# A change to a kernel

A Trainium2 kernel in raw Bass. Each change is traced through the code before it is run; then its result is given, and at the end why.

## The inputs

From the reference program:

~~~python
D_MODEL = 1024
BATCH = 1
SEQ = 256
DEPTH = 1
D_MIX = D_MODEL
ATTN_WIDTH = D_MIX // 2
CONV_WIDTH = D_MIX - ATTN_WIDTH
N_HEADS = 8
HEAD_DIM = ATTN_WIDTH // N_HEADS
CONV_KERNEL = 31
MOBA_BLOCK = 256
MOBA_TOPK = 3
Q_CHUNK = 64
ROPE_THETA = 10000.0
D_FF = -(-8 * D_MODEL // (3 * 256)) * 256
EPS = 1e-6
D_IN = 3 * ATTN_WIDTH + 2 * CONV_WIDTH
DEPTH_2 = 2
CHUNK = 64
Q_BLOCK = 128
N_MIXERS = 2
N_HEADS_2 = 16
HEAD_DIM_2 = 64
D_ATT = N_HEADS_2 * HEAD_DIM_2
SSM_GROUP = 16
D_SSM = D_MODEL
N_GROUPS = D_SSM // SSM_GROUP
STATE = 64
_FF_RAW = -(-8 * D_MODEL // 3)
D_FF_2 = -(-_FF_RAW // 256) * 256
N_FOX = (DEPTH_2 + 1) // 2
N_S5 = DEPTH_2 // 2
DT_MIN = 1e-3
DT_MAX = 1e-1
_drawn_inputs = setup_inputs
def setup_inputs(seed=0):
    out = dict(first_inputs(seed))
    for name, value in second_inputs(seed + 1).items():
        if name != "x":
            out[name + "_2"] = value
    return out
def setup_inputs(seed=0):
    import zlib
    import numpy as np
    out = dict(_drawn_inputs(seed))
    spreads = {}
    factors = {'norm1_g': 3.243,
     'glu_b': 3.31,
     'q_norm_g': 8.0,
     'k_norm_g': 8.0,
     'conv_ln_g': 3.288,
     'conv_ln_b': 3.356,
     'norm2_g': 2.704,
     'fox_q_gain_2': 4.9,
     'fox_k_gain_2': 4.862,
     's5_lam_re_2': 200.0,
     'mix_post_gain_2': 12.055,
     'ffn_pre_gain_2': 7.476,
     'ffn_post_gain_2': 42.208,
     's5_log_dt_2': 54.784,
     's5_lam_im_2': 50.032,
     's5_b_re_2': 64.0,
     's5_b_im_2': 64.0,
     's5_c_re_2': 64.0,
     's5_c_im_2': 64.0}
    for name, (base, spread) in spreads.items():
        noise = np.random.default_rng([zlib.crc32(name.encode()), seed]).standard_normal(out[name].shape)
        drawn = base * np.exp(spread * noise) if base else spread * noise
        out[name] = jnp.asarray(drawn.astype(out[name].dtype))
    for name, factor in factors.items():
        out[name] = (out[name] * factor).astype(out[name].dtype)
    return out
~~~

## The kernel

This version passes the check below. Parts that the changes do not touch are left out, as marked.

~~~python
import math
from contextlib import ExitStack
import numpy as np
import concourse.bass as bass
from concourse import mybir
F32 = mybir.dt.float32
F32R = mybir.dt.float32r
BF16 = mybir.dt.bfloat16
ACT = mybir.ActivationFunctionType
ALU = mybir.AluOpType
AX = mybir.AxisListType
P = 128
TOK = 256
RT = TOK // P
D = 1024
KT = D // P
DFF = 2816
FT = DFF // P
FP = FT // 2
EPS = 1e-6
HD = 64
H1 = 8
H2 = 16
AW = H1 * HD
# ... lines 25 to 30 stand in the diff
T = 8
NCH = TOK // T
GB = 4
NBLK = NG // GB
UNIT = 2048
RAW = 4
RING = 2
NEG = -3.0e38
NORMS = ("n1", "q", "k", "ln", "f1", "fp", "blk0", "blk1", "blk2", "blk3", "pm0", "f2", "pf0", "s", "pm1", "f3", "pf1")
NORM_COUNTS = {st: 1 if st in ("q", "k", "ln") or st[:3] == "blk" else RT for st in NORMS}
class Program:
    def __init__(self, nc, ctx, io):
        self.nc, self.ctx, self.io = nc, ctx, io
        self.sems = {}
        self.plan_units()
        self.place()
    KINDS = {
        "nat_ready": (("n1", "ao", "f1", "fp", "fo", "f2", "s", "f3"), 2),
        "transposed": (("n1", "ao", "f1", "fp", "fo", "f2", "s", "f3"), 8),
# ... lines 50 to 60 left out
        "probs": (("a1", "a2"), {"a1": 2 * H1, "a2": 2 * H2}), "max": (("a1", "a2"), {"a1": 2 * H1, "a2": 2 * H2}),
        "scores": (("a1", "a2"), {"a1": H1, "a2": H2}), "turned": (("a1", "a2"), {"a1": H1, "a2": H2}),
        "pt": (("a1", "a2"), {"a1": H1, "a2": H2}), "out": (("a1", "a2"), {"a1": H1, "a2": H2}),
        "heads_in": (("a1", "a2"), {"a1": H1, "a2": H2}), "heads_out": (("a1", "a2"), {"a1": H1, "a2": H2}),
    }
    def resolve(self, name):
# ... lines 67 to 71 left out
        if kind in ("transposed", "high_ready", "act_ready"):
            counts["ao"] = KT // 2
        return "all_" + kind, sum(counts[s] for s in stages[:stages.index(stage)])
    def sem(self, name):
        shared, _ = self.resolve(name)
        if shared not in self.sems:
            self.sems[shared] = self.ctx.enter_context(self.nc.semaphore(shared))
        return self.sems[shared]
    def past(self, name, value):
        return self.sem(name), self.resolve(name)[1] + value
    def plan_units(self):
        io = self.io
        self.units = []
        self.first = {}
# ... lines 86 to 114 left out
        fox = io["fox_w_in_2"][0]
        for name, c0 in (("fox", D), ("q0", 0), ("v0", 2 * D), ("k1", D + 512), ("q1", 512), ("v1", 2 * D + 512),
                         ("g0", 3 * D), ("g1", 3 * D + 512)):
            half_k(name, fox, c0, 1)
# ... lines 119 to 124 left out
    def place(self):
# ... lines 126 to 128 left out
        def at(name, shape, dt, offset):
            return nc.alloc_sbuf_tensor_at(name, shape, dt, offset=offset)
        def fixed(name, shape, dt):
            nonlocal cur
            t = at(name, shape, dt, cur)
            self.where[name] = cur
            cur += (int(np.prod(shape[1:])) * (2 if dt == BF16 else 4) + 31) // 32 * 32
            return t
        self.where = {}
        self.x = fixed("x_res", [P, RT, D], F32)
        self.nat = fixed("nat", [P, RT, D], F32)
        self.actH = fixed("actH", [P, KT, TOK], F32R)
        self.actL = fixed("actL", [P, KT, TOK], F32R)
# ... lines 142 to 163 left out
        self.nmax, self.rsum, self.rinv = (fixed(n, [P, RT, H2], F32) for n in ("nmax", "rsum", "rinv"))
        R0 = cur
        class Pen:
            def __init__(s, base, top=end):
                s.cur, s.top = base, top
            def __call__(s, name, shape, dt=F32):
                t = at(name, shape, dt, s.cur)
                self.where[name] = s.cur
# ... lines 172 to 195 left out
        pen = Pen(self.where["postgain0"], self.where["postgain0"] + 8192)
        self.lamdt = pen("s5_lamdt", [P, 3, NG])
        self.small = {n: self.lamdt[:, i] for i, n in enumerate(("LR", "LI", "ldt"))}
# ... lines 199 to 202 left out
        self.hpad = pen("hpad", [P, 4, TAPS - 1 + TOK])
        self.cacc = pen("cacc", [P, 4, TOK])
        self.csig = pen("csig", [P, 4, TOK])
        self.qn, self.kn = pen("qn", [P, RT, AW]), pen("kn", [P, RT, AW])
        self.vn = pen("vn", [P, RT, AW])
        self.qt, self.kt1 = pen("qt1", [HD, H1, TOK]), pen("kt1", [HD, H1, TOK])
# ... lines 209 to 211 left out
        self.ctmp = pen("ctmp", [P, TOK])
        self.dtaps = at("dtaps", [P, 2 * TAPG, P], F32, self.where["nat"])
        self.sq1 = at("sq1", [P, RT, AW], F32, self.where["csig"])
        self.csq = at("csq", [P, 4, TOK], F32, self.where["csig"])
        self.rope = at("rope", [P, RT, 2, HD], F32, self.where["pt1"] + 2048)
        self.diag = at("diag", [P, 2 * P], F32, self.where["p1"])
        self.rtmp = at("rtmp", [P, AW], F32, self.where["p1"])
        self.rtmp2 = at("rtmp2", [P, AW], F32, self.where["pt1"])
        pen = Pen(R0, P0)
        self.gH, self.gL = pen("gH", [P, FT, TOK], F32R), pen("gL", [P, FT, TOK], F32R)
        self.sg = pen("sg", [P, 2 * TOK])
        self.prod = pen("prod", [P, 2 * TOK])
        pen = Pen(R0)
        AUG = HD + 2
        self.qa, self.ka = pen("qa", [P, RT, H2, AUG]), pen("ka", [P, RT, H2, AUG])
        self.va = pen("va", [P, RT, D])
        self.ga = pen("ga", [P, RT, D])
        self.qt2, self.kt2 = pen("qt2", [AUG, H2, TOK]), pen("kt2", [AUG, H2, TOK])
        self.p2, self.pt2 = pen("p2", [P, 2, 384]), pen("pt2", [P, 2, 384])
        self.sq2 = pen("sq2", [P, RT, 512])
        self.wf = pen("wf", [P, KT, H2])
# ... lines 233 to 238 stand in the diff
        self.Uall = pen("Uall", [P, 16, 4, NCH])
        self.CT, self.ST = pen("CT", [P, NG, NCH]), pen("ST", [P, NG, NCH])
        d0 = pen.cur
        self.D0 = pen("D0", [P, NG, NCH])
        self.X33 = at("X33", [P, NG, NCH + 1], F32, d0)
        self.uT = self.nat[:].rearrange("p h (t j c) -> p h t j c", t=T, j=4)
        self.TTab = at("TTab", [P, NG, P], F32, R0)
        self.sgT, self.yoT = (at(n, [P, KT, TOK], F32, R0 + 8192 * i) for i, n in enumerate(("sgT", "yoT")))
        self.yoH, self.yoL = (at(n, [P, KT, TOK], F32R, R0 + 8192 * i) for i, n in ((2, "yoH"), (3, "yoL")))
        self.ygT = at("ygT", [P, KT, TOK], F32, self.where["Uall"])
        self.V = at("Vst", [P, NG, NCH], F32, self.where["actH"])
        self.W = at("Wst", [P, NG, NCH], F32, self.where["actL"])
        self.Ur = at("Ur", [P, 16, T, SC], F32, self.where["actL"])
        self.Vc = at("Vc", [P, 16, P], F32, self.where["actL"])
        self.Ysb = at("Ysb", [P, T, 16, SC], F32, self.where["CT"])
        self.ctmp1 = at("ctmp1", [P, NG, 16], F32, self.where["Uall"])
        self.ctmp2 = at("ctmp2", [P, NG, 16], F32, self.where["Uall"] + 4096)
        self.ps = ctx.enter_context(nc.psum_tensor("ps", [P, 8, 512], F32))
# ... lines 257 to 269 left out
    def split_high(self, act, n0, it=0):
        n = n0 + 4 * it
        act.wait_ge(self.landed[n0 % RAW], 16 * (n0 // RAW + 1) + 16 * it)
        if n0 >= RING:
            act.wait_ge(self.used, n - RING + 1)
        act.activation(self.whi[:, n0 % RING, :], self.wraw[:, n0 % RAW, :], ACT.Copy).then_inc(self.hi_done, 1)
    def split_low(self, dve, n0, it=0):
        n = n0 + 4 * it
        dve.wait_ge(self.hi_done, n + 1)
        dve.tensor_tensor(self.wlo[:, n0 % RING, :], self.wraw[:, n0 % RAW, :],
                          self.whi[:, n0 % RING, :].bitcast(F32), ALU.subtract).then_inc(self.lo_done, 1)
    def mm_features(self, pe, n0, bank, it=0, ready=None, order=range(KT)):
        pe.wait_ge(self.lo_done, n0 + 4 * it + 1)
        s = n0 % RING
        for f in range(2):
            out = self.ps[:, bank, f * TOK:(f + 1) * TOK]
            for i, k in enumerate(order):
# ... lines 287 to 290 left out
                pe.matmul(out, wh, self.actH[:, k, :], start=(i == 0), stop=False)
                pe.matmul(out, wh, self.actL[:, k, :], start=False, stop=False)
                last = pe.matmul(out, wl, self.actH[:, k, :], start=False, stop=(i == KT - 1))
        last.then_inc(self.used, 1)
    def mm_quarter(self, pe, n0, banks, half, k, ready=None):
        if k == 0:
            pe.wait_ge(self.lo_done, n0 + 1)
        s = n0 % RING
        ka = 4 * half + k
        if ready is not None:
            pe.wait_ge(*self.past(ready, ka + 1))
        wh, wl = self.whi[:, s, k * 512:(k + 1) * 512], self.wlo[:, s, k * 512:(k + 1) * 512]
        for r in range(RT):
            out = self.ps[:, banks[r], :]
            xh, xl = self.actH[:, ka, r * P:(r + 1) * P], self.actL[:, ka, r * P:(r + 1) * P]
            pe.matmul(out, xh, wh, start=(ka == 0), stop=False)
            pe.matmul(out, xh, wl, start=False, stop=False)
            last = pe.matmul(out, xl, wh, start=False, stop=(ka == KT - 1))
        if k == 3:
            last.then_inc(self.used, 1)
    def mm_half_k(self, pe, n0, banks, half, ready=None):
        for k in range(4):
            self.mm_quarter(pe, n0, banks, half, k, ready)
    def mm_k_pair(self, pe, n0, base, xh, xl, k0, kn, waits=(), step=1, first=None):
# ... lines 315 to 318 left out
        for k, r in order:
# ... lines 320 to 322 left out
            h, l = xh[:, k0 + k, r * P:(r + 1) * P], xl[:, k0 + k, r * P:(r + 1) * P]
# ... lines 324 to 335 left out
    def tp_spot(self, kt, banks):
        b, h = banks[kt % len(banks)], kt // len(banks)
        return self.ps[:, b, h * TOK:(h + 1) * TOK]
    def keep_warm(self, pe, bank, count=WARM):
        for _ in range(count):
            pe.matmul(self.ps[:, bank, :].rearrange("p (a b) -> p a b", a=4), self.identb[:],
                      self.identb[:].unsqueeze(1).to_broadcast([P, 4, P]), start=True, stop=True)
    def pe_turn(self, pe, st, banks, n=KT, scaled=True):
        def one(kt, r):
            out = self.tp_spot(kt, banks)[:, r * P:(r + 1) * P]
# ... lines 346 to 349 left out
        early = len(banks) if scaled else 0
# ... lines 351 to 356 left out
        for kt in range(early, n):
            if kt >= len(banks):
                pe.wait_ge(*self.past(st + "_act_ready", kt - len(banks) + 1))
# ... lines 360 to 362 left out
    def act_turn(self, act, st, banks, n=KT, gain=None):
        for kt in range(n):
            act.wait_ge(*self.past(st + "_transposed", kt + 1))
            g = 1.0 if gain is None else self.vec[:, gain + kt:gain + kt + 1]
            act.activation(self.actH[:, kt, :], self.tp_spot(kt, banks), ACT.Copy, scale=g)\
               .then_inc(self.sem(st + "_high_ready"), 1)
    def dve_turn(self, dve, st, banks, n=KT, gain=None):
        for kt in range(n):
            dve.wait_ge(*self.past(st + "_high_ready", kt + 1))
            hi = self.actH[:, kt, :].bitcast(F32)
            if gain is None:
                i = dve.tensor_tensor(self.actL[:, kt, :], self.tp_spot(kt, banks), hi, ALU.subtract)
            else:
                i = dve.scalar_tensor_tensor(self.actL[:, kt, :], self.tp_spot(kt, banks),
                                             self.vec[:, gain + kt:gain + kt + 1], hi, ALU.mult, ALU.subtract)
# ... lines 378 to 389 left out
    def pool_rstd(self, pool, st, mean_of, ready, cols=None):
        for i, c in enumerate((slice(0, 1), slice(1, 2)) if cols is None else (slice(0, cols),)):
# ... lines 392 to 425 left out
    def act_pair(self, act, st, n0, a, f0, it=0, f_step=0):
# ... lines 427 to 431 left out
        self.split_high(act, n0 + 2, it)
        self.split_high(act, n0 + 3, it)
# ... lines 434 to 437 left out
    def dve_pair(self, dve, st, n0, a, f0, it=0, f_step=0):
        f = f0 + f_step * it
        self.split_low(dve, n0 + 2, it)
# ... lines 441 to 446 left out
        self.split_low(dve, n0 + 3, it)
# ... lines 448 to 450 left out
        dve.tensor_tensor(lo, self.prod[:].rearrange("p (a b) -> p a b", a=2), hi.bitcast(F32), ALU.subtract)\
# ... lines 452 to 461 left out
    def pe_ffn(self, pe, st, a, prep=False):
# ... lines 463 to 469 left out
        for i in range(FT // 2):
            if i == 0:
                pe.wait_ge(*self.past(act_ready, KT))
# ... lines 473 to 477 left out
    def act_ffn(self, act, st, a, prep=False):
# ... lines 479 to 482 left out
        for i in range(FT // 2):
            if n + i + 2 < len(self.units) and i < FT // 2 - 1:
                self.split_high(act, n + i + 2)
            if prep and i % 2 == 1:
                self.act_prep(act, a, FP + i // 2)
    def dve_ffn(self, dve, st, a):
# ... lines 489 to 491 left out
        for i in range(FT // 2 - 1):
            if n + i + 2 < len(self.units):
                self.split_low(dve, n + i + 2)
# ... lines 495 to 621 left out
    def pe_heads(self, pe, st, src, heads, ready, value, banks, first_fill):
        pe.wait_ge(*self.past(ready, value))
        w = src.shape[-1]
        for f in range((heads[1] - heads[0]) // 2):
# ... lines 626 to 628 left out
            for i in range(2):
                for r in range(RT):
                    c = (2 * i + r) * P
                    last = pe.transpose(self.ps[0:w, banks[n % 2], c:c + P], src[:, r, heads[0] + 2 * f + i, :],
                                        self.ident[:])
            last.then_inc(self.sem(st + "_heads_in"), 1)
    def act_heads(self, act, st, dst, heads, banks, first_fill):
        w = dst.shape[0]
        for f in range((heads[1] - heads[0]) // 2):
# ... lines 638 to 640 left out
            act.activation(dst[:, h:h + 2, :], self.ps[0:w, banks[n % 2], :].rearrange("p (h t) -> p h t", h=2),
# ... lines 642 to 644 left out
        self.eng, self.sem, self.n = eng, sem, 0
# ... lines 646 to 649 left out
    def wait(self, n=None):
# ... lines 651 to 672 left out
def cmul(c, pool, out, x, y, tmp, shape):
# ... lines 674 to 680 left out
    c.step(pool.tensor_tensor(orr, orr, t1, ALU.subtract))
# ... lines 682 to 702 left out
def pool_s5_scalars(m, c, pool):
# ... lines 704 to 713 left out
    c(ts(s["k"], s["k"], ROUND, None, ALU.subtract))
    for i, part in enumerate((PI_A, PI_B, PI_C)):
        c(ts(s["t"], s["k"], part, None, ALU.mult))
        c(tt(s["thr"], s["th"] if i == 0 else s["thr"], s["t"], ALU.subtract))
# ... lines 718 to 722 left out
def pool_s5_growth(m, c, pool):
# ... lines 724 to 728 left out
    c.step(ts(s["eb"], s["eb"], 1.0, None, ALU.subtract))
# ... lines 730 to 732 left out
    c(tt(s["eb"], s["eb"], s["em"], ALU.subtract))
# ... lines 734 to 743 left out
    c(tt(s["nre"], s["nre"], s["sh"], ALU.subtract))
    for out, (a, b), (d, e), op in (("zr", ("nre", "LR"), ("ai", "LI"), ALU.add),
                                    ("zi", ("ai", "LR"), ("nre", "LI"), ALU.subtract)):
# ... lines 747 to 750 left out
def pool_s5_inputs(m, c, pool):
# ... lines 752 to 755 left out
    for out, a, b, op in ((m.BB1, re, im, ALU.subtract), (m.BB2, im, re, ALU.add)):
# ... lines 757 to 771 left out
def pool_s5_phases(m, c, pool):
# ... lines 773 to 775 left out
    while n < T:
# ... lines 777 to 781 left out
        c.step(pool.tensor_tensor(cr, t[0], t[1], ALU.subtract))
# ... lines 783 to 796 left out
def build(nc, io, out):
    with ExitStack() as ctx:
        m = Program(nc, ctx, io)
        sem, ps, first = m.sem, m.ps, m.first
# ... lines 801 to 804 left out
        def _(sp):
            for r in range(RT):
                sp.dma_start(m.x[:, r, :], X_IN[r * P:(r + 1) * P, :]).then_inc(sem(f"x_in{r}"), 16)
            def ffn(st, wg, wu):
                n = first[st + ".up"]
                def pair(n0, c, it):
                    for i, w in enumerate((wg, wu)):
# ... lines 812 to 839 left out
        def _(pool):
# ... lines 841 to 860 left out
            def conv(k0, k1):
                acc = m.cacc[:, 2, :]
                for k in range(k0, k1):
                    w = m.taps[:, 4 * k + 2:4 * k + 3].to_broadcast([P, TOK])
                    src, out = m.hpad[:, 2, k:k + TOK], acc if k == 0 else m.ctmp[:]
                    c(pool.tensor_tensor(out, src, w, ALU.mult))
                    if k == 0:
                        c(pool.tensor_tensor(acc, acc, m.vec[:, DWB + 2:DWB + 3].to_broadcast([P, TOK]), ALU.add))
# ... lines 869 to 897 left out
            for i, (t, g) in enumerate(((m.ka, 3), (m.qa, 2), (m.ka, 3), (m.qa, 2))):
# ... lines 899 to 913 left out
            for j in range(4):
                pool.wait_ge(*m.past("zs_done", j + 1))
                g = slice(16 * j, 16 * j + 16)
                pool.tensor_tensor(m.W[:, g, :], m.W[:, g, :], m.CT[:, g, :], ALU.mult).then_inc(sem("zc"), 1)
            m.pool_rstd(pool, "pm1", D, "pm1_squares")
            m.pool_rstd(pool, "f3", D, "f3_squares")
            m.pool_rstd(pool, "pf1", D, "pf1_squares")
        @block.tensor
        def _(pe):
            idn = m.ident
            pe.wait_ge(*m.past("consts", 1))
            m.keep_warm(pe, 7, 8)
            m.pe_turn(pe, "n1", (4, 5, 6, 7, 2, 3))
            for i in range(4):
                m.mm_features(pe, first["u"] + i, i, ready="n1_act_ready" if i == 0 else None)
            for name, banks in (("q", (4, 5)), ("k", (6, 7)), ("v", (0, 1))):
                if name == "v":
                    pe.wait_ge(*m.past("glu", 4))
# ... lines 932 to 937 stand in the diff
            pe.wait_ge(*m.past("v_out", 2))
            def conv_and_norm(i):
                h, part = divmod(i, 3)
                if h < 4:
                    for k in range(TAPG * h + 3 * part, min(TAPG * h + 3 * part + 3, TAPG * h + TAPG, TAPS)):
                        if k % TAPG == 0:
                            pe.wait_ge(*m.past("dtaps_ready", h + 1))
                        last = pe.matmul(ps[:, 2, 0:TOK], m.dtaps[:, k % (2 * TAPG), :], m.hpad[:, 3, k:k + TOK],
                                         start=(k == 0), stop=(k == TAPS - 1))
                    if part == 2:
                        last.then_inc(sem("conv_tensor"), 1)
                elif (h, part) == (5, 0):
                    pe.wait_ge(*m.past("conv_done", 1))
                    pe.wait_ge(*m.past("conv_pool", 1))
                    for j in range(4):
                        last = pe.matmul(ps[:, 3, 0:TOK], m.ones[:], m.cacc[:, j, :], start=(j == 0), stop=(j == 3))
                    last.then_inc(sem("ln_sum"), 1)
                elif (h, part) == (7, 0):
                    pe.wait_ge(*m.past("ln_sq", 1))
                    for r in range(RT):
                        for j in range(4):
                            last = pe.matmul(ps[:, 3, r:r + 1], m.csq[:, j, r * P:(r + 1) * P], m.ones[:, 0:1],
                                             start=(j == 0), stop=(j == 3))
# ... lines 961 to 966 stand in the diff
            m.mm_k_pair(pe, n, 4, m.actH, m.actL, 0, KT, ao)
            pe.wait_ge(*m.past("ln_diag", 2))
            pe.matmul(ps[:, 3, 0:TOK], m.ones[:], m.diag[:], start=True, stop=True).then_inc(sem("ln_spread"), 1)
            m.mm_k_pair(pe, n + 1, 4, m.actH, m.actL, 2, KT, (("ao_act_ready", 3),))
            m.mm_k_pair(pe, n + 2, 4, m.actH, m.actL, 4, KT, (("conv_low", 1),))
            m.mm_k_pair(pe, n + 3, 4, m.actH, m.actL, 6, KT, (("conv_low", 3),), first="o1_first")
            m.keep_warm(pe, 3, 8)
            m.pe_turn(pe, "f1", (0, 1, 2, 3, 6, 7))
# ... lines 975 to 997 stand in the diff
                    pe.matmul(ps[:, 1, H2:2 * H2], m.ones[:], lf[:, 0, :], start=True, stop=False)
                    pe.matmul(ps[:, 1, H2:2 * H2], m.tri[:], lf[:, 1, :], start=False, stop=True)\
                      .then_inc(sem("csum"), 1)
            pe.wait_ge(*m.past("c_cols", 4))
            m.pe_heads(pe, "a2", m.ka, (0, 8), "gained", 2, (2, 3), 0)
            m.pe_heads(pe, "a2", m.qa, (0, 8), "gained", 4, (2, 3), 4)
            pe.wait_ge(*m.past("a2_heads_out", 8))
            pe.wait_ge(*m.past("fox_out", 6))
            def others_a(i):
                if i in (8, 16):
                    pe.wait_ge(*m.past("fox_out", 6 + i // 4))
                m.mm_quarter(pe, n + 6 + i // 4, (6, 7), i // 4 % 2, i % 4)
            m.pe_attention(pe, "a2", (0, 8), m.qt2, m.kt2, m.va, m.p2, m.pt2, (0, 1), (2, 3),
                           lambda r, h: ps[:, 4 + r, h * HD:(h + 1) * HD], others_a)
            pe.wait_ge(*m.past("a2_pt", 8))
            m.pe_heads(pe, "a2", m.ka, (8, 16), "gained", 6, (2, 3), 8)
            m.pe_heads(pe, "a2", m.qa, (8, 16), "gained", 8, (2, 3), 12)
            pe.wait_ge(*m.past("a2_heads_out", 16))
            pe.wait_ge(*m.past("fox_out", 12))
            def others_b(i):
                i -= 24
                if i % 3 == 2:
                    return
                i = i // 3 * 2 + i % 3
                if i == 0:
                    pe.wait_ge(*m.past("half_out", 2))
                if i == 8:
                    pe.wait_ge(*m.past("fox_out", 14))
# ... lines 1026 to 1031 stand in the diff
                            (("fo_act_ready", 2 * i + 1),), first="o2_first" if i == 3 else None)
            m.keep_warm(pe, 3)
            m.pe_turn(pe, "f2", (0, 1, 2, 3, 6, 7))
            m.pe_ffn(pe, "f2", 4)
            m.keep_warm(pe, 7)
            m.pe_turn(pe, "s", (4, 5, 6, 7, 2, 3))
            for i in range(4):
                m.mm_features(pe, first["s"] + i, i, ready="s_act_ready" if i == 0 else None)
            pe.wait_ge(*m.past("ut_a", 2))
            pe.wait_ge(*m.past("ut_d", 2))
            for h in range(2):
                for t in range(T):
                    i = T * h + t
                    last = pe.transpose(ps[:, 4 + i // 4, (i % 4) * P:(i % 4 + 1) * P],
                                        m.uT[:, h, t, :, :].rearrange("p j c -> p (j c)"), idn[:])
                    if i % 4 == 3:
                        last.then_inc(sem("u_chunked"), 1)
            for q in range(16):
                if q % 8 == 0:
                    pe.wait_ge(*m.past("ur_a", q // 8 + 1))
                    pe.wait_ge(*m.past("ur_d", q // 8 + 1))
                last = pe.transpose(ps[:, q // 4, (q % 4) * P:(q % 4 + 1) * P],
                                    m.Ur[:, q, :, :].rearrange("p t c -> p (t c)"), idn[:])
# ... lines 1055 to 1060 left out
                for j in range(4):
                    last = pe.matmul(ps[32 * j:32 * j + 32, 4 + q // 4, (q % 4) * P:(q % 4 + 1) * P],
                                     m.Uall[:, q, j, :], m.RTab[:, 16 * j + q, :], start=True, stop=True)
                if q % 4 == 3:
                    last.then_inc(sem("v_done"), 1)
            for q in range(16):
                if q % 4 == 0:
                    pe.wait_ge(*m.past("vc_a" if q % 8 == 0 else "vc_d", q // 8 + 1))
                last = pe.transpose(ps[:, q // 4, (q % 4) * P:(q % 4 + 1) * P], m.Vc[:, q, :], idn[:])
                if q % 4 == 3:
                    last.then_inc(sem("v_turned"), 1)
            def swap(j, src, bank, ready, value, done):
                pe.wait_ge(*m.past(ready, value))
                pe.matmul(ps[:, bank, :], m.swap[:],
                          src[:, 16 * j:16 * j + 16, :].rearrange("p g c -> p (g c)"), start=True, stop=True)\
                  .then_inc(sem(done), 1)
            pe.wait_ge(*m.past("vo_a", 2))
            for j in range(4):
# ... lines 1079 to 1084 stand in the diff
            for q in range(16):
                for j in range(4):
                    o = ps[32 * j:32 * j + 32, q // 4, (q % 4) * P:(q % 4 + 1) * P]
                    pe.matmul(o, m.Uall[:, q, j, :], m.TTab[:, 16 * j + q, :], start=True, stop=False)
                    last = pe.matmul(o, m.X33[:, 16 * j + q, 0:NCH], m.OTab[:, 16 * j + q, :], start=False, stop=True)
                if q % 4 == 3:
                    last.then_inc(sem("y_done"), 1)
            for h in range(2):
                pe.wait_ge(*m.past("y_out_a", h + 1))
                pe.wait_ge(*m.past("y_out_d", h + 1))
                for t in range(T):
                    i = T * h + t
                    last = pe.transpose(ps[:, 4 + i // 4, (i % 4) * P:(i % 4 + 1) * P],
                                        m.Ysb[:, t, 8 * h:8 * h + 8, :].rearrange("p q c -> p (q c)"), idn[:])
                last.then_inc(sem("y_turned"), 1)
            for i in range(4):
                m.mm_features(pe, first["glu"] + i, i, ready="yg_act_ready" if i == 0 else None,
                              order=Y_ORDER)
            for i in range(4):
                m.mm_k_pair(pe, first["o3"] + i, 4, m.yoH, m.yoL, 2 * i, KT, (("yo_low", i + 1),), step=0,
                            first="o3_first" if i == 3 else None)
            m.keep_warm(pe, 3)
# ... lines 1107 to 1109 left out
        def _(act):
# ... lines 1111 to 1115 left out
            m.split_high(act, 0)
            act.wait_ge(*m.past("vectors_in", 16))
            m.act_turn(act, "n1", (4, 5, 6, 7, 2, 3), gain=N1)
            m.split_high(act, 1)
# ... lines 1120 to 1126 left out
            m.split_high(act, 2)
            m.split_high(act, 3)
            m.split_high(act, 4)
            for j in range(4):
                act.wait_ge(m.used, first["u"] + 3 + j // 2)
                act.activation(m.csig[:, j, :], ps[:, 2 + j // 2, (j % 2) * TOK:(j % 2 + 1) * TOK], ACT.Sigmoid,
                               bias=m.vec[:, GLUB + 4 + j:GLUB + 5 + j]).then_inc(sem("sig"), 1)
            m.split_high(act, 5)
            m.split_high(act, 6)
            m.split_high(act, 7)
            def head_squares(st, banks, unit, sq):
                act.wait_ge(m.used, unit)
                for r in range(RT):
                    act.activation(sq[:, r, :], ps[:, banks[r], :], ACT.Square).then_inc(sem(st + "_sq"), 1)
# ... lines 1141 to 1150 left out
            m.split_high(act, 8)
# ... lines 1152 to 1157 left out
            act.wait_ge(*m.past("n1_transposed", KT))
            tap_diagonals(0)
            m.split_high(act, 9)
            act.wait_ge(*m.past("q_head_sums", 1))
            head_squares("k", (6, 7), first["k"] + 2, m.sq1)
            m.split_high(act, 10)
            m.split_high(act, 11)
# ... lines 1165 to 1182 left out
            m.split_high(act, 12)
            act.wait_ge(*m.past("ln_second", 1))
            act.wait_ge(*m.past("ln_normed", 1))
            def cv_high(j):
                act.wait_ge(*m.past("cv_silu", j + 1))
                act.activation(m.actH[:, 4 + j, :], m.csq[:, j, :], ACT.Copy).then_inc(sem("cv_high"), 1)
# ... lines 1189 to 1193 left out
            cv_high(3)
            m.split_high(act, 13)
            m.split_high(act, 14)
            for r in range(RT):
                m.act_squares(act, "f1", m.x[:, r, :], r, *m.past("f1_x_ready", r + 1))
            m.act_turn(act, "f1", (0, 1, 2, 3, 6, 7), gain=N2)
            m.split_high(act, 15)
            m.act_ffn(act, "f1", 4, prep=True)
            for r in range(RT):
                m.act_squares(act, "fp", m.x[:, r, :], r, *m.past("fp_x_ready", r + 1))
            for i in range(2):
                act.wait_ge(*m.past(f"prep_stored{i}", 48 * (NBLK // 2) + 1))
            act.dma_start(m.wf[:], io["fox_w_in_2"][0][:, 4 * D:4 * D + H2].rearrange("(k p) c -> p k c", p=P))\
               .then_inc(sem("wf_in"), 16)
            act.dma_start(m.fb[:], io["fox_b_f_2"].to_broadcast([P, H2])).then_inc(sem("fb_in"), 16)
            act.dma_start(m.gb[0][:], io["mix_post_gain_2"][0:1, :].to_broadcast([P, D])).then_inc(sem("gain0_in"), 16)
            act.dma_start(m.gb[1][:], io["ffn_post_gain_2"][0:1, :].to_broadcast([P, D])).then_inc(sem("gain1_in"), 16)
            m.act_turn(act, "fp", (0, 1, 2, 3, 4, 5), gain=MIXPRE)
# ... lines 1212 to 1217 stand in the diff
            act.activation(m.fl[:, 3], m.fl[:, 2], ACT.Ln, bias=1.0).then_inc(sem("f_ln"), 1)
            n = first["fox"]
            def block_out(i, banks):
                act.wait_ge(m.used, n + 2 * i + 2)
                half = i // 3 if i < 6 else i - 6
                for r in range(RT):
                    b = ps[:, banks[r], :]
                    if i < 6 and i % 3 < 2:
                        t = (m.ka, m.qa)[i % 3]
                        act.activation(t[:, r, 8 * half:8 * half + 8, 0:HD], b.rearrange("p (h d) -> p h d", d=HD),
                                       ACT.Copy).then_inc(sem("fox_out"), 1)
                    else:
                        f, dst = (ACT.Copy, m.va) if i < 6 else (ACT.Sigmoid, m.ga)
                        act.activation(dst[:, r, 512 * half:512 * half + 512], b, f).then_inc(sem("fox_out"), 1)
            def block_squares(i):
                if i < 6 and i % 3 < 2:
                    half, t = i // 3, (m.ka, m.qa)[i % 3]
                    blk = i if i < 2 else i - 1
                    if blk > 0:
                        act.wait_ge(*m.past(f"blk{blk - 1}_head_sums", 1))
                    for r in range(RT):
                        act.wait_ge(*m.past("fox_out", 2 * i + r + 1))
                        act.activation(m.sq2[:, r, :].rearrange("p (h d) -> p h d", d=HD),
# ... lines 1241 to 1248 stand in the diff
            m.act_heads(act, "a2", m.qt2, (0, 8), (2, 3), 4)
            for h in range(16):
                m.act_attention(act, "a2", h, m.p2, rsum, nmax, (0, 1))
                for j in units_done(h):
                    if j % 2 == 1:
                        block_out(j // 2, (6, 7) if h < 8 else (4, 5))
                        block_squares(j // 2)
                    m.split_high(act, n + j + 2)
                if h == 7:
                    m.act_heads(act, "a2", m.kt2, (8, 16), (2, 3), 8)
                    m.act_heads(act, "a2", m.qt2, (8, 16), (2, 3), 12)
            m.act_turn(act, "fo", (0, 1, 2, 3))
            n = first["o2"]
            for i in range(3):
                m.split_high(act, n + 2 + i)
            m.act_norms(act, "pm0", "f2", 4, "o2_first", n + 4)
            act.dma_start(m.gb[0][:], io["mix_post_gain_2"][1:2, :].to_broadcast([P, D])).then_inc(sem("gain0_in"), 16)
            m.act_turn(act, "f2", (0, 1, 2, 3, 6, 7), gain=FFNPRE)
            m.split_high(act, n + 5)
# ... lines 1268 to 1279 left out
            m.split_high(act, n + 1)
            for i in range(4):
# ... lines 1282 to 1285 left out
                if i < 3:
                    m.split_high(act, n + 2 + i)
# ... lines 1288 to 1306 left out
            m.split_high(act, n + 5)
# ... lines 1308 to 1312 left out
            for i, kt in enumerate(Y_ORDER + (None,)):
# ... lines 1314 to 1316 left out
                if i > 0:
                    act.wait_ge(*m.past("gelu", i))
                    act.activation(m.actH[:, Y_ORDER[i - 1], :], m.ygT[:, Y_ORDER[i - 1], :], ACT.Copy)\
                       .then_inc(sem("yg_high_ready"), 1)
            n = first["glu"]
            for i in range(4):
# ... lines 1323 to 1325 left out
                m.split_high(act, n + 2 + i)
# ... lines 1327 to 1330 left out
            for i in range(1, 4):
                m.split_high(act, n + 1 + i)
            m.act_norms(act, "pm1", "f3", 4, "o3_first", n + 4)
            m.act_turn(act, "f3", (0, 1, 2, 3, 6, 7), gain=FFNPRE + 8)
            m.split_high(act, n + 5)
# ... lines 1336 to 1338 left out
        def _(dve):
# ... lines 1340 to 1342 left out
            m.split_low(dve, 0)
            dve.wait_ge(*m.past("vectors_in", 16))
            m.dve_turn(dve, "n1", (4, 5, 6, 7, 2, 3), gain=N1)
            for i in range(1, 5):
                m.split_low(dve, i)
            for j in range(4):
                dve.wait_ge(*m.past("sig", j + 1))
                dve.scalar_tensor_tensor(m.hpad[:, j, TAPS - 1:], ps[:, j // 2, (j % 2) * TOK:(j % 2 + 1) * TOK],
                                         m.vec[:, GLUB + j:GLUB + j + 1], m.csig[:, j, :], ALU.add, ALU.mult)\
                   .then_inc(sem("glu"), 1)
            m.split_low(dve, 5)
# ... lines 1354 to 1358 left out
            def conv(count):
                for _ in range(min(count, len(taps_left))):
                    k, j = taps_left.pop(0)
                    w = m.taps[:, 4 * k + j:4 * k + j + 1]
                    src = m.hpad[:, j, k:k + TOK]
# ... lines 1364 to 1377 left out
            def head_norms(st, banks, t, ki, unit):
# ... lines 1379 to 1381 left out
                if st == "q":
                    conv(4)
                    m.split_low(dve, unit)
# ... lines 1385 to 1390 left out
                for r in range(RT):
                    rs = m.rs[:, 8 * r:8 * r + 8].unsqueeze(2).to_broadcast([P, 8, HD])
                    c(dve.tensor_tensor(hd(m.rtmp[:]), hd(ps[:, banks[r], :]), rs, ALU.mult))
# ... lines 1394 to 1402 left out
                    if st == "q" and r == 0:
                        m.split_low(dve, unit + 1)
                    dve.wait_ge(*m.past(st + "_ready", r + 1))
            conv(6)
            m.split_low(dve, 6)
            conv(4)
            m.split_low(dve, 7)
            head_norms("q", (4, 5), m.qn, 0, 8)
            head_norms("k", (6, 7), m.kn, 1, 10)
            m.split_low(dve, 10)
            m.split_low(dve, 11)
            def conv_and_norm(h):
                if h < 5:
                    conv(12)
                if h == 4:
                    dve.wait_ge(*m.past("conv_tensor", 4))
                    c.wait()
                    dve.tensor_scalar(m.cacc[:, 3, :], ps[:, 2, 0:TOK], m.vec[:, DWB + 3:DWB + 4], None, ALU.add)\
                       .then_inc(sem("conv_done"), 1)
                if h == 5:
                    dve.wait_ge(*m.past("ln_sum", 1))
                    dve.scalar_tensor_tensor(m.cacc[:], ps[:, 3:4, 0:TOK].to_broadcast([P, 4, TOK]), -1.0 / AW,
# ... lines 1425 to 1445 left out
            dve.tensor_tensor(m.cacc[:], m.cacc[:], ps[:, 3:4, 0:TOK].to_broadcast([P, 4, TOK]), ALU.mult)\
               .then_inc(sem("ln_normed"), 1)
            m.split_low(dve, 12)
            for j in range(4):
                dve.wait_ge(*m.past("cv_high", j + 1))
                dve.tensor_tensor(m.actL[:, 4 + j, :], m.csq[:, j, :], m.actH[:, 4 + j, :].bitcast(F32),
                                  ALU.subtract).then_inc(sem("conv_low"), 1)
            m.split_low(dve, 13)
            m.split_low(dve, 14)
            def residual(st, base, first, used):
                for r in range(RT):
                    dve.wait_ge(*(m.past(first, 1) if r == 0 else (m.used, used)))
                    xr = m.x[:, r, :].rearrange("p (a b) -> p a b", a=2)
                    dve.tensor_tensor(xr, xr, m.acc_row(base, r), ALU.add).then_inc(sem(st + "_x_ready"), 1)
            residual("f1", 4, "o1_first", m.first["o1"] + 4)
            m.dve_scale(dve, "f1")
            m.dve_turn(dve, "f1", (0, 1, 2, 3, 6, 7), gain=N2)
            m.split_low(dve, 15)
            m.dve_ffn(dve, "f1", 4)
            n = first["fox"]
            residual("fp", 0, "f1_first", n)
# ... lines 1467 to 1475 stand in the diff
            dve.scalar_tensor_tensor(m.fl[:, 1], m.fl[:, 0], -1.0, m.fl[:, 0], ALU.mult, ALU.max)\
               .then_inc(sem("f_abs"), 1)
            dve.wait_ge(*m.past("f_ln", 1))
            dve.scalar_tensor_tensor(m.fl[:, 1], m.fl[:, 0], 0.0, m.fl[:, 3], ALU.min, ALU.subtract)\
               .then_inc(sem("logf"), 1)
            def head_sums(blk):
                st = f"blk{blk}"
                dve.wait_ge(*m.past(st + "_sq", 2))
                dve.reduce_sum(m.ss[:], m.sq2[:].rearrange("p r (h d) -> p (r h) d", d=HD), AX.X)\
                   .then_inc(sem(st + "_head_sums"), 1)
            def head_norm(blk):
                dve.wait_ge(*m.past(f"blk{blk}_rstd", 1))
                t, h0 = (m.ka, m.qa)[blk % 2], 8 * (blk // 2)
                for r in range(RT):
                    v = t[:, r, h0:h0 + 8, 0:HD]
# ... lines 1491 to 1501 stand in the diff
                        dve.tensor_copy(m.qa[:, r, :, HD + 1:HD + 2], cs).then_inc(sem("c_cols"), 1)
                        dve.tensor_scalar(m.ka[:, r, :, HD:HD + 1], cs, -1.0, None, ALU.mult).then_inc(sem("c_cols"), 1)
                if i < 2:
                    head_sums(i)
            def others(h):
                if h == 3:
                    head_sums(2)
                if h == 4:
                    head_norm(2)
                if h == 6:
                    head_sums(3)
                if h == 7:
                    head_norm(3)
                if h == 14:
                    dve.wait_ge(*m.past("fox_out", 14))
                    for r in range(RT):
                        t = m.nat[:, r, 0:512]
                        dve.tensor_tensor(t, t, m.ga[:, r, 0:512], ALU.mult).then_inc(sem("fo_gated"), 1)
# ... lines 1520 to 1523 left out
                for j in units_done(7 if h == 8 and not second else h):
                    m.split_low(dve, n + j + 2)
            def half_out(half, banks, done):
# ... lines 1527 to 1529 left out
                for r in range(RT):
                    dve.tensor_tensor(m.nat[:, r, 64 * h0:64 * h0 + 512].rearrange("p (h d) -> p h d", d=HD),
                                      ps[:, banks[r], :].rearrange("p (h d) -> p h d", d=HD),
# ... lines 1533 to 1547 left out
            for j in units_done(15):
                m.split_low(dve, n + j + 2)
            n = first["o2"]
            for i in range(3):
                m.split_low(dve, n + 2 + i)
# ... lines 1553 to 1555 left out
            m.split_low(dve, n + 5)
# ... lines 1557 to 1561 left out
            m.split_low(dve, n + 1)
            for i in range(4):
# ... lines 1564 to 1567 left out
                if i < 3:
                    m.split_low(dve, n + 2 + i)
# ... lines 1570 to 1599 left out
            for j in range(4):
# ... lines 1601 to 1603 left out
                dve.tensor_tensor(m.X33[:, grp[j], 1:NCH + 1], m.W[:, grp[j], :], m.V[:, grp[j], :], ALU.subtract)\
                   .then_inc(sem("states"), 1)
            m.split_low(dve, n + 5)
# ... lines 1607 to 1610 left out
            def yg_low(i):
                kt = Y_ORDER[i]
                dve.wait_ge(*m.past("yg_high_ready", i + 1))
                dve.tensor_tensor(m.actL[:, kt, :], m.ygT[:, kt, :], m.actH[:, kt, :].bitcast(F32), ALU.subtract)\
                   .then_inc(sem("yg_act_ready"), 1)
            for i, kt in enumerate(Y_ORDER):
# ... lines 1617 to 1626 left out
            def yo_low(i):
                dve.wait_ge(*m.past("yo_high", i + 1))
                t = slice(2 * i, 2 * i + 2)
                dve.tensor_tensor(m.yoL[:, t, :], m.yoT[:, t, :], m.yoH[:, t, :].bitcast(F32), ALU.subtract)\
                   .then_inc(sem("yo_low"), 1)
            n = first["glu"]
            for i in range(4):
# ... lines 1634 to 1636 left out
                m.split_low(dve, n + 2 + i)
# ... lines 1638 to 1641 left out
            for i in range(1, 4):
                m.split_low(dve, n + 1 + i)
# ... lines 1644 to 1646 left out
            m.split_low(dve, n + 5)
# ... lines 1648 to 1652 left out
def rope_table():
    pos = np.arange(TOK, dtype=np.float32)
# ... lines 1655 to 1659 left out
def lay_out(inputs):
# ... lines 1661 to 1665 left out
    vec.append(np.zeros((P, VCOLS - SKIP - KT), np.float32))
# ... lines 1667 to 1677 left out
def kernel(**inputs):
# ... lines 1679 to 1682 left out
    io = {name: nc.dram_tensor(f"in_{name}", a.shape, mybir.dt.from_np(a.dtype), kind="ExternalInput").ap()
          for name, a in arrays.items()}
    out = nc.dram_tensor("out", (1, TOK, D), F32, kind="ExternalOutput").ap()
# ... lines 1686 to 1688 left out
~~~

## The check

Each version is built for the chip and then run in the instruction-level simulator with its race detector on. The run must end, and the outputs must be finite and agree with the reference within bounds. A version can fail by a data race, a semaphore race, a deadlock, NaN or inf, wrong values, a read of memory that it has not written, or a refusal by the build. The simulator fills memory that was never written with NaN and refuses most reads of bytes that still belong to an earlier tile. The race detector takes semaphore waits and drains, with what follows from them, as order. Queue order serves between TensorE's matmuls and transposes, except in the row-tile case below; on another engine it does not order a compute instruction's write after an earlier compute instruction's read, whatever the distance. It also counts as data races, when nothing orders them, two engines on one PSUM bank and 32-partition quadrant, reads included; two matmuls from different row tiles of one tiling mode into one bank and quadrant; and two Pool instructions in which different Q7 cores both read or both write the same 16 partitions, the cores being counted from each operand's start partition. A wait on an engine's compute instruction covers its earlier compute instructions. Most reads of SBUF or PSUM bytes last written under another tensor's name are refused, padding included.

## Change 1, to the kernel above

~~~diff
--- before.py
+++ after.py
@@ -25,6 +25,10 @@
 TAPS = 31
 TAPG = 8
 WARM = 17
+KW_K = 16
+KW_AO = 7
+KW_FO = 12
+KW_T = 18
 VCOLS = 80
 NG = 64
 SC = 16
@@ -233,6 +237,7 @@
         self.wfH, self.wfL = pen("wfH", [P, KT, H2], F32R), pen("wfL", [P, KT, H2], F32R)
         self.fb = pen("fb", [P, H2])
         self.fl = pen("fl", [P, 4, RT, H2])
+        self.fT = at("fT", [H2, TOK], F32, self.where["p2"])
         pen = Pen(R0)
         self.RTab = pen("RTab", [P, NG, P])
         self.OTab = pen("OTab", [P, NG, P])
@@ -932,6 +937,7 @@
                 for h in range(2):
                     m.mm_half_k(pe, first[name] + h, banks, h)
             m.pe_heads(pe, "a1", m.qn[:].rearrange("p r (h d) -> p r h d", d=HD), (0, H1), "q_ready", 2, (2, 3), 0)
+            m.keep_warm(pe, 4, KW_K)
             m.pe_heads(pe, "a1", m.kn[:].rearrange("p r (h d) -> p r h d", d=HD), (0, H1), "k_ready", 2, (2, 3),
                        H1 // 2)
             pe.wait_ge(*m.past("a1_heads_out", H1))
@@ -961,6 +967,7 @@
                     last.then_inc(sem("ln_second"), 1)
             m.pe_attention(pe, "a1", (0, H1), m.qt, m.kt1, m.vn, m.p1, m.pt1, (4, 5), (6, 7),
                            lambda r, h: ps[:, r, h * HD:(h + 1) * HD], conv_and_norm)
+            m.keep_warm(pe, 6, KW_AO)
             m.pe_turn(pe, "ao", (0, 1, 2), n=4, scaled=False)
             n = first["o1"]
             ao = (("ao_act_ready", 1),)
@@ -975,23 +982,30 @@
             m.pe_ffn(pe, "f1", 4, prep=True)
             m.keep_warm(pe, 4)
             m.pe_turn(pe, "fp", (0, 1, 2, 3, 4, 5))
-            pe.wait_ge(*m.past("fp_act_ready", KT))
-            pe.wait_ge(*m.past("wf_split", 2))
-            for r in range(RT):
-                for k in range(KT):
-                    xh, xl = m.actH[:, k, r * P:(r + 1) * P], m.actL[:, k, r * P:(r + 1) * P]
-                    o = ps[:, 0, H2 * r:H2 * r + H2]
-                    pe.matmul(o, xh, m.wfH[:, k, :], start=(k == 0), stop=False)
-                    pe.matmul(o, xh, m.wfL[:, k, :], start=False, stop=False)
-                    last = pe.matmul(o, xl, m.wfH[:, k, :], start=False, stop=(k == KT - 1))
+            n = first["fox"]
+            m.mm_half_k(pe, n, (6, 7), 0, "fp_act_ready")
+            pe.wait_ge(*m.past("wf_split", 1))
+            for k in range(KT):
+                pe.wait_ge(*m.past("fp_act_ready", k + 1))
+                o = ps[0:H2, 3, 0:TOK]
+                pe.matmul(o, m.wfH[:, k, :], m.actH[:, k, :], start=(k == 0), stop=False)
+                pe.matmul(o, m.wfL[:, k, :], m.actH[:, k, :], start=False, stop=False)
+                last = pe.matmul(o, m.wfH[:, k, :], m.actL[:, k, :], start=False, stop=(k == KT - 1))
             last.then_inc(sem("f_done"), 1)
-            n = first["fox"]
-            for i, banks in enumerate(((4, 5), (6, 7), (4, 5))):
+            for k in range(4):
+                m.mm_quarter(pe, n + 1, (6, 7), 1, k)
+                if k == 1:
+                    pe.wait_ge(*m.past("f_out", 1))
+                    for r in range(RT):
+                        last = pe.transpose(ps[:, 0, H2 * r:H2 * r + H2], m.fT[:, r * P:(r + 1) * P],
+                                            idn[0:H2, 0:H2])
+                    last.then_inc(sem("f_turned"), 1)
+            for i, banks in ((1, (4, 5)), (2, (6, 7))):
                 if i == 2:
                     pe.wait_ge(*m.past("fox_out", 2))
                 for h in range(2):
                     m.mm_half_k(pe, n + 2 * i + h, banks, h)
-                if i == 0:
+                if i == 1:
                     pe.wait_ge(*m.past("logf", 1))
                     lf = m.fl[:, 1]
                     pe.matmul(ps[:, 1, 0:H2], m.tri[:], lf[:, 0, :], start=True, stop=True)
@@ -1026,6 +1040,7 @@
                 m.mm_quarter(pe, n + 12 + i // 4, (4, 5), i // 4 % 2, i % 4)
             m.pe_attention(pe, "a2", (8, 16), m.qt2, m.kt2, m.va, m.p2, m.pt2, (0, 1), (2, 3),
                            lambda r, h: ps[:, 6 + r, (h - 8) * HD:(h - 7) * HD], others_b)
+            m.keep_warm(pe, 2, KW_FO)
             m.pe_turn(pe, "fo", (0, 1, 2, 3), scaled=False)
             for i in range(4):
                 m.mm_k_pair(pe, first["o2"] + i, 4, m.actH, m.actL, 2 * i, KT,
@@ -1079,6 +1094,7 @@
                 swap(j, m.V, 4 + j, "vo_d", 2, "vs_done")
             for j in range(4):
                 swap(j, m.W, j, "scanned", j + 1, "zs_done")
+            m.keep_warm(pe, 7, KW_T)
             pe.wait_ge(*m.past("t_in", 16 * T))
             pe.wait_ge(*m.past("o_in", 16))
             pe.wait_ge(*m.past("states", 4))
@@ -1212,6 +1228,7 @@
             act.wait_ge(*m.past("wf_in", 16))
             act.activation(m.wfH[:], m.wf[:], ACT.Copy).then_inc(sem("wf_high"), 1)
             m.split_high(act, first["fox"] + 1)
+            m.split_high(act, first["fox"] + 2)
             act.wait_ge(*m.past("f_abs", 1))
             act.activation(m.fl[:, 2], m.fl[:, 1], ACT.Exp, scale=-1.0).then_inc(sem("f_exp"), 1)
             act.wait_ge(*m.past("f_exp", 1))
@@ -1241,8 +1258,9 @@
                                        t[:, r, 8 * half:8 * half + 8, 0:HD], ACT.Square)\
                            .then_inc(sem(f"blk{blk}_sq"), 1)
             for i in range(3):
-                m.split_high(act, n + 2 * i + 2)
-                block_out(i, (6, 7) if i == 1 else (4, 5))
+                if i > 0:
+                    m.split_high(act, n + 2 * i + 2)
+                block_out(i, (4, 5) if i == 1 else (6, 7))
                 m.split_high(act, n + 2 * i + 3)
                 block_squares(i)
             m.act_heads(act, "a2", m.kt2, (0, 8), (2, 3), 0)
@@ -1467,9 +1485,12 @@
             m.dve_scale(dve, "fp")
             m.dve_turn(dve, "fp", (0, 1, 2, 3, 4, 5), gain=MIXPRE)
             dve.wait_ge(*m.past("wf_high", 1))
-            dve.tensor_tensor(m.wfL[:], m.wf[:], m.wfH[:].bitcast(F32), ALU.subtract).then_inc(sem("wf_split"), 2)
+            dve.tensor_tensor(m.wfL[:], m.wf[:], m.wfH[:].bitcast(F32), ALU.subtract).then_inc(sem("wf_split"), 1)
             m.split_low(dve, n + 1)
             dve.wait_ge(*m.past("f_done", 1))
+            dve.tensor_copy(m.fT[:], ps[0:H2, 3, 0:TOK]).then_inc(sem("f_out"), 1)
+            m.split_low(dve, n + 2)
+            dve.wait_ge(*m.past("f_turned", 1))
             dve.wait_ge(*m.past("fb_in", 16))
             c(dve.tensor_tensor(m.fl[:, 0], ps[:, 0, 0:2 * H2].rearrange("p (r h) -> p r h", r=2),
                                 m.fb[:].unsqueeze(1).to_broadcast([P, RT, H2]), ALU.add))
@@ -1491,11 +1512,11 @@
                     dve.tensor_tensor(v, v, m.rs[:, 8 * r:8 * r + 8].unsqueeze(2).to_broadcast([P, 8, HD]),
                                       ALU.mult).then_inc(sem("head_normed"), 1)
             for i in range(3):
-                m.split_low(dve, n + 2 * i + 2)
                 if i > 0:
+                    m.split_low(dve, n + 2 * i + 2)
                     head_norm(i - 1)
                 m.split_low(dve, n + 2 * i + 3)
-                if i == 0:
+                if i == 1:
                     dve.wait_ge(*m.past("csum", 1))
                     for r in range(RT):
                         cs = ps[:, 1, H2 * r:H2 * r + H2].unsqueeze(2)
~~~

### Trace

1. Hunks in order.
- Constants KW_K=16, KW_AO=7, KW_FO=12, KW_T=18.
- New tensor `fT` [16, 256] F32 at the base of `p2`.
- `keep_warm` on bank 4 between the a1 q and k head transposes.
- `keep_warm` on bank 6 after a1 attention.
- PE fox block. Unit n goes first into banks (6,7). The forget logits are computed transposed into `ps[0:16, 3, 0:256]`. Unit n+1 is quartered, with two transposes into bank 0 after k=1. Blocks 1 and 2 use (4,5) and (6,7), and csum moves to i==1. New semaphores are `f_out` and `f_turned`.
- `keep_warm` on bank 2 before "fo", and on bank 7 after the swaps.
- ACT: `split_high(n+2)` moves ahead of `f_abs`, and the banks are swapped in `block_out`.
- DVE: `wf_split` increments by 1, a copy to `fT` is added, `split_low(n+2)` is earlier, and the csum read is at i==1.

2. `fT` space and name. It takes 1024 bytes in partitions 0-15. `p2` is [P,2,384] F32, 3072 bytes, so it fits and nothing grows. `where["p2"]` is set by the pen call just above. The only writer before the read is `dve.tensor_copy(m.fT[:], ...)`, all 16x256. The PE reads it in two halves after `f_out` 1, so the name agrees.

3. Does the `fT` write collide with earlier contents there? By size, `p2` starts at R0 + 2*8448 + 2*8192 + 2*16384 = R0+66048. The f1 `gH`, `gL`, `sg` and `prod` end at R0+49152. The table-preparation buffers may lie there. The chain is: the ACT queue waits `prep_stored0/1` before it issues the `wf` DMA, then comes `wf_in`, `wfH`, `wf_high`, `wf_split`, PE, `f_done`, and then the DVE write. Accesses retired by the store are therefore ordered. The later `p2` write by ACT needs a2 scores, which PE issues after the `fT` transposes. That closes both sides.

4. Logit matmul operands. The stationary operand is `wfH[:, k, :]` [128,16] and the moving operand is `actH[:, k, :]` [128,256], both F32R. The output is [16,256] in one bank, 1024 bytes. The sum is H·H + L·H + H·L, the same three products as before. `start` is at k=0 and `stop` at k=7 on the last matmul. One group is open in bank 3.

5. Is bank 3 free at k=0? `tp_spot` with six banks puts kt=3 in bank 3, and kt=6,7 in banks 0 and 1. Before the f loop, `mm_half_k(..., 0, "fp_act_ready")` waits for ka+1 = 1..4. The value 4 comes from the DVE instruction that read bank 3, which itself waited for ACT's `high_ready` 4. Both readers are done.

6. Banks 6 and 7 for unit n. They held f1 FFN or preparation data. ACT and DVE finish those reads before their own fp turns, and PE waits `fp_act_ready` 1, a DVE increment behind an ACT one. A wait on an engine's compute instruction covers its earlier compute instructions, so the reuse is ordered. The preparation's exact banks are left out, but the order holds for any of them.

7. Unit n+1 has no `ready`. It reads `actH/actL` k=4..7. The f loop waited `fp_act_ready` up to 8, so the operands are there. The banks 6,7 groups stay open across the f matmuls, but those write bank 3 and the transposes write bank 0. The PSUM page of the Trainium skill says a first matmul clears bits only in its own bank and quadrants, so the partial sums survive.

8. Transposes: in [16,128], identity [16,16], out [128,16] at columns 0..15 and 16..31 of bank 0. The F32 dtypes match. Bank 0 previously held kt=0 and kt=6, both read by `fp_act_ready` 8. Every instruction writing bank 0 here starts at row 0, so no second row tile appears. DVE then reads `ps[:, 0, 0:32]` as (r h), which matches `H2*r`. The copy from `ps[0:16, 3, ...]` to `fT` keeps partitions 0-15 and is ordinary for DVE.

9. Could the new handshake lock?
- PE: unit n (lo_done n+1), `wf_split` 1, f loop, `f_done`. Then quarters 0 and 1 of n+1 (lo_done n+2), wait `f_out`, transposes, `f_turned`, quarters 2 and 3.
- DVE: fp turn, `wf_split`, `split_low(n+1)`, wait `f_done`, copy, `split_low(n+2)`, wait `f_turned`.
- ACT: `wfH`, `split_high(n+1)` (used n), `split_high(n+2)` (used n+1), `f_abs`.

`used` n+1 comes from unit n, ahead of everything in dispute. `split_low(n+2)` needs hi_done n+3, which needs only that. `f_out` precedes it. No cycle. The SP load of n+2 is left out, but the four-slot ring needs only n-2 consumed.

10. Slot reuse: unit n+2 shares slot n%2 with unit n. ACT writes `whi` after used n+1. DVE writes `wlo` after hi_done n+3, hence after the same point. Ordered.

11. The rest of the fox loop.
- ACT i=0: `block_out(0,(6,7))` at used n+2, then split n+3.
- ACT i=1: split n+4 (used n+3), block from (4,5) at used n+4, split n+5.
- ACT i=2: n+6, block from (6,7) at used n+6, n+7.
- DVE i=0: low n+3 and sums 0. i=1: low n+4, norm 0, low n+5, csum, sums 1. i=2: low n+6, norm 1, low n+7.
- PE: n+2, n+3, logf, csum, then `fox_out` 2, n+4, n+5.

Every unit is split once. `logf` needs `f_exp`/`f_ln`, both ahead of ACT's loop. PE's n+3 needs ACT's i=0, which needs used n+2 only. csum comes after used n+4 and DVE's low n+5 needs only that. No cycle.

12. Bank reuse in the same place. Block 1 into (4,5): kt=4,5 were read by `fp_act_ready` 8. Block 2 into (6,7): `fox_out` 2 covers both reads of block 0. `others_a` uses (6,7) and a2 outputs use (4,5), both after `fox_out` 6. Bank 1 for csum held kt=1,7, already read. `c_cols` still reaches 4 before the heads.

13. Names: `f_out` and `f_turned` end in kinds listed for a1/a2. Is the resolver confused? Its body is left out, but `v_out` and `v_turned` have the same form in the passing code and use direct counts. `wf_split` drops to 1 on both sides.

14. The warmers. Bank 4: `q_ready` 2 was awaited by `pe_heads` and follows DVE's products from both q banks; ACT's squares precede the sums. Banks 6 and 2: the last head's output matmul needs its `pt` copy, so the turned banks are read.

15. Warmer on bank 7 at the swaps. `swap(3, m.V, 7, ...)` puts needed data there, so is it overwritten early? PE then waits `scanned` 4 for the last W swap. W group 3 is scanned after rotating V with that swap result, so its reader comes first. The rotation lines are left out, but the dataflow demands this. The W swaps sit in banks 0..3, untouched. The y transposes rewrite bank 7 later on the same engine.

16. Weighing. No fault is found. The riskiest accesses are the bank 7 warmer, ordered by the `scanned` 4 wait, and the bank 3 logits, ordered by the `fp_act_ready` 4 wait inside `mm_half_k`. Residual risk lies in the omitted rotation and SP lines. The forecast is a pass.

Verdict before the run: it passes the check (chance of passing: 85 in 100).

### Result

The version passed the check.

## Why change 1 passed

A near version failed with a data race:

~~~text
PsumBankConflict: PSUM bank conflict (core 0): PE WRITE(ps) and the earlier Activation READ(ps) both use PSUM bank 4, partitions 0-31, and nothing orders them: the earlier instruction is Activation instruction #275 and engine PE is only synchronized with Activation instructions through #272.
Prior Instruction I-6211 : ACT Activation wait:S[all_transposed]>=25 out=[dt.float32r@actH_51_set+1024:[[2048, 128], [1, 256]]] in=[dt.float32@ps_set+2048:[[4096, 128], [1, 256]], 0, dt.float32@vectors_64_set+20:[[204, 128], [1, 1]], 0] func=ActivationFunctionType.Copy  update:S[all_high_ready]++1
[cut]
~~~

From that version to this one:

~~~diff
--- before.py
+++ after.py
@@ -984,9 +984,9 @@
             m.pe_turn(pe, "fp", (0, 1, 2, 3, 4, 5))
             n = first["fox"]
-            m.mm_half_k(pe, n, (4, 5), 0, "fp_act_ready")
+            m.mm_half_k(pe, n, (6, 7), 0, "fp_act_ready")
             pe.wait_ge(*m.past("wf_split", 1))
             for k in range(KT):
                 pe.wait_ge(*m.past("fp_act_ready", k + 1))
-                o = ps[0:H2, 7, 0:TOK]
+                o = ps[0:H2, 3, 0:TOK]
                 pe.matmul(o, m.wfH[:, k, :], m.actH[:, k, :], start=(k == 0), stop=False)
                 pe.matmul(o, m.wfL[:, k, :], m.actH[:, k, :], start=False, stop=False)
@@ -994,5 +994,5 @@
             last.then_inc(sem("f_done"), 1)
             for k in range(4):
-                m.mm_quarter(pe, n + 1, (4, 5), 1, k)
+                m.mm_quarter(pe, n + 1, (6, 7), 1, k)
                 if k == 1:
                     pe.wait_ge(*m.past("f_out", 1))
@@ -1001,5 +1001,5 @@
                                             idn[0:H2, 0:H2])
                     last.then_inc(sem("f_turned"), 1)
-            for i, banks in ((1, (6, 7)), (2, (4, 5))):
+            for i, banks in ((1, (4, 5)), (2, (6, 7))):
                 if i == 2:
                     pe.wait_ge(*m.past("fox_out", 2))
@@ -1261,5 +1261,5 @@
                 if i > 0:
                     m.split_high(act, n + 2 * i + 2)
-                block_out(i, (6, 7) if i == 1 else (4, 5))
+                block_out(i, (4, 5) if i == 1 else (6, 7))
                 m.split_high(act, n + 2 * i + 3)
                 block_squares(i)
@@ -1489,5 +1489,5 @@
             m.split_low(dve, n + 1)
             dve.wait_ge(*m.past("f_done", 1))
-            dve.tensor_copy(m.fT[:], ps[0:H2, 7, 0:TOK]).then_inc(sem("f_out"), 1)
+            dve.tensor_copy(m.fT[:], ps[0:H2, 3, 0:TOK]).then_inc(sem("f_out"), 1)
             m.split_low(dve, n + 2)
             dve.wait_ge(*m.past("f_turned", 1))
~~~

The delicate place is starting unit n while the "fp" turn is still being read out. `m.pe_turn(pe, "fp", (0, 1, 2, 3, 4, 5))` puts kt=4 in bank 4 and kt=5 in bank 5. The call `mm_half_k(..., 0, "fp_act_ready")` waits for only 1, 2, 3, 4 before its four quarters. The first of those waits says nothing about the readers of kt=4.

This version sends unit n to `(6, 7)`, banks the turn never uses, so the early start is safe. Banks 4 and 5 are written by block 1 only after the logit loop has waited for `fp_act_ready` up to 8. The logits go to bank 3, whose kt=3 readers are covered by value 4.

The near version used `(4, 5)`. Its message shows a PE write against the Activation read of bank 4 into `actH` at element 1024, which is 4*256, hence kt=4. PE was synchronized only through Activation #272, while the read is #275. The PE instruction is not printed; likely it is unit n's first matmul. Its wait for value 1 adds nothing, since `pe_turn` already waited for value 2 before kt=7, and #272 fits the kt=1 read if the turn's reads are numbered in sequence.

The deciding rule is in the message and in the PSUM page of the Trainium skill: two engines on one bank and quadrant need an order. That page says the hardware raises an error instead of stalling, so the near version could be harmful on a chip if the two accesses met.

The trace in hindsight. The forecast was right. Steps 5, 6 and 12 decided it. Bank 3 is covered by `fp_act_ready` 4. Banks 6 and 7 lie outside the six turn banks. Banks 4 and 5 are reused only after value 8.

Recounted: `p2` starts at R0+66048, the f1 buffers end at R0+49152, and `fT` takes 1024 of 3072 bytes. 

Step 3 on the preparation buffers, step 6 on the earlier reads of banks 6 and 7, step 9 on the loads, step 13 on the resolver, step 14 on the attention body and step 15 on the rotation rest on left-out lines. The pass settles them for the checker only; nothing was run on a chip. Step 16 ranked the bank 7 warmer and bank 3 highest and did not single out the choice of `(6, 7)` over `(4, 5)`.

To carry over. When matmuls are moved up to start on a partly finished transpose turn, list the turn's banks by kt and check that each bank written early is either outside the list or has its own readers covered by the wait value reached at that point.
